# A change to a kernel

A Trainium2 kernel in Tile. Each change is traced through the code before it is run; then its result is given, and at the end why.

## The inputs

From the reference program:

~~~python
D_MODEL = 1024
BATCH = 1
SEQ = 512
DEPTH = 1
CTX_LEN = 256
GRID_W = 64
EPS = 1e-6
HG_HEADS = 4
HG_DK = 128
HG_DV = 128
HG_KDIM = HG_HEADS * HG_DK
HG_WIDTH = HG_HEADS * HG_DV
CHUNK = 32
HY_WIDTH = 512
HY_SHORT = 3
HY_EMB = 33
HY_FILTER_HIDDEN = 64
HY_FILTER_SCALE = 0.05
HY_DECAY_TARGET = 1e-2
HY_FAST_PCT = 0.3
HY_SLOW_PCT = 1.5
SPLIT_POINTS = (HG_KDIM, 2 * HG_KDIM, 3 * HG_KDIM, 3 * HG_KDIM + HG_WIDTH,
                3 * HG_KDIM + 2 * HG_WIDTH, 3 * HG_KDIM + 2 * HG_WIDTH + 3 * HY_WIDTH)
IN_WIDTH = 3 * HG_KDIM + 2 * HG_WIDTH + 3 * HY_WIDTH + 2 * D_MODEL
N_GROUPS = 4
EXPERTS_PER_GROUP = 8
TOP_K = 2
D_EXPERT = 512
kernel_name = "hybrid_hgrn2_hyena_hmoe_dit_block"
F32 = jnp.float32
~~~

The reference program's inputs, by name, type and shape:

~~~text
x: float32 [1, 512, 1024]
c: float32 [1, 1024]
ctx: float32 [1, 256, 1024]
c_ctx: float32 [1024]
ada_w: float32 [1, 1024, 6144]
ada_b: float32 [1, 6144]
norm1_g: float32 [1, 1024]
norm2_g: float32 [1, 1024]
w_in: float32 [1, 1024, 6144]
hgrn_lb: float32 [2, 2, 512]
hgrn_norm_g: float32 [1, 128]
hy_conv_w: float32 [1, 3, 1536]
hy_conv_b: float32 [1, 1536]
hy_filt_w1: float32 [1, 33, 64]
hy_filt_b1: float32 [1, 64]
hy_filt_freq1: float32 [1, 64]
hy_filt_w2: float32 [1, 64, 64]
hy_filt_b2: float32 [1, 64]
hy_filt_freq2: float32 [1, 64]
hy_filt_w3: float32 [1, 64, 1024]
hy_d: float32 [1, 512]
w_proj_a: float32 [1, 512, 1024]
w_proj_b: float32 [1, 512, 1024]
w_out: float32 [1, 1024, 1024]
moe_router_g_w: float32 [1, 1024, 4]
moe_router_g_b: float32 [1, 4]
moe_router_e_w: float32 [1, 4, 1024, 8]
moe_router_e_b: float32 [1, 4, 8]
moe_w_gate: float32 [1, 4, 8, 1024, 512]
moe_w_up: float32 [1, 4, 8, 1024, 512]
moe_w_down: float32 [1, 4, 8, 512, 1024]
final_norm_g: float32 [1024]
~~~

## The kernel

This version passes the check below. Parts that the changes do not touch are left out, as marked.

~~~python
# ... lines 1 to 5 stand in the diff
from concourse.bass import ds
from concourse._compat import with_exitstack
F32 = mybir.dt.float32
F32R = mybir.dt.float32r
BF = mybir.dt.bfloat16
I32 = mybir.dt.int32
AF = mybir.ActivationFunctionType
OP = mybir.AluOpType
AX = mybir.AxisListType
P = 128
T = 512
NT = 4
TC = 256
D = 1024
KD = 8
# ... lines 21 to 32 stand in the diff
R2 = 3
ORD = (7, 0, 3, 2, 4, 5, 1, 6)
LEAD = 4
# ... lines 36 to 42 stand in the diff
NW = 12
LK = (2, 2)
PN = ()
# ... lines 46 to 58 stand in the diff
    V, G = nc.vector, nc.gpsimd
    dbg = dbg or {}
    PSUM = bass.MemoryType.PSUM
    NOSYNC = mybir.DependencyInfo(mybir.DependencyClass.NoSync, mybir.DependencyReason.DATA)
    def dump(name, tile_ap, idx=None):
        if name in dbg:
            dst = dbg[name] if idx is None else dbg[name][idx]
            nc.sync.dma_start(dst, tile_ap)
    const = ctx.enter_context(tc.tile_pool(name="const", bufs=1))
    dram = ctx.enter_context(tc.tile_pool(name="dram", bufs=1, space=bass.MemoryType.DRAM))
    pp = ctx.enter_context(tc.tile_pool(name="pp", bufs=1, space=PSUM))
    base = ctx.enter_context(tc.tile_pool(name="base", bufs=1))
    mid = ctx.enter_context(tc.tile_pool(name="mid", bufs=1))
    front = ExitStack()
    fp = front.enter_context(tc.tile_pool(name="front", bufs=1))
    def ps_mm(shape=(P, 512)):
        return pp.tile(list(shape), F32, name="ps_mm", tag="mm", bufs=4)
    def ps_t(shape=(P, 512)):
        return pp.tile(list(shape), F32, name="ps_t", tag="t", bufs=4)
    def th(name, shape=(P, 512), dt=F32):
        return fp.tile(list(shape), dt, name=name, tag="h", bufs=NB)
    def tj(name, shape=(P, 512), dt=F32):
        return fp.tile(list(shape), dt, name=name, tag="j", bufs=NJ)
    def ts(name, shape=(P, 512), dt=F32):
        return fp.tile(list(shape), dt, name=name, tag="s", bufs=3)
    def ta(name, shape=(P, 2, 512), dt=F32):
        return mid.tile(list(shape), dt, name=name, tag="a", bufs=NA)
    def unit(name, shape, dt=F32):
        return base.tile(list(shape), dt, name=name, tag="w8", bufs=NU)
    gate, users = [None], []
    def act(o, i, f, **kw):
        r = nc.scalar.activation(o, i, f, **kw)
        if f not in (AF.Copy, AF.Identity, AF.Square):
            users.append(r)
            if gate[0] is not None:
                tc.add_manual_dep(r.ins, gate[0].ins.name, NOSYNC, reason="activation table")
        return r
# ... lines 96 to 102 left out
    def mm(o, l, r, start=True, stop=True):
        nc.tensor.matmul(o, l, r, start=start, stop=stop)
# ... lines 105 to 108 left out
    def split(view, shape):
        hi = fp.tile(list(shape), F32R, name="wh", tag="wh", bufs=2)
        lo = fp.tile(list(shape), F32R, name="wl", tag="wl", bufs=2)
        act(hi, view, AF.Copy)
        V.tensor_sub(lo, view, hi)
        return hi, lo
    def later(r):
        return tc.keep_in_program_order(r)
    cst = const.tile([P, C_N], F32, name="cst")
    nc.sync.dma_start(cst, a["k_cst"])
    zT = th("zT")
    nc.sync.dma_start(zT[0:33], a["k_z"])
# ... lines 121 to 124 left out
    for j, n in enumerate(("hy_filt_b1", "hy_filt_freq1", "hy_filt_b2", "hy_filt_freq2")):
# ... lines 126 to 129 left out
    ident = cst[:, C_ID:C_ID + P]
    maskf = cst[:, C_MF:C_MF + P]
    ones_m = cst[:, C_ONE:C_ONE + P]
# ... lines 133 to 135 left out
    G.dma_start(rowp, a["k_row"])
    w3 = ta("w3")
# ... lines 138 to 142 left out
    G.dma_start(prow[81:97], a["ada_b"][0, 0:2 * D].rearrange("(k p) -> k p", p=P))
# ... lines 144 to 152 left out
    def warm(n):
        p = ps_t()
# ... lines 155 to 167 left out
    xs_d = dram.tile([T, D], F32, name="xs_d")
    mrow_d = dram.tile([4, D], F32, name="mrow_d")
# ... lines 170 to 181 left out
    for i in range(NT):
        x = ta("x", (P, D))
        nc.sync.dma_start(x, a["x"][0, i * P:(i + 1) * P, :])
        xts.append(x)
    cpos = th("cpos")
    nc.sync.dma_start(cpos, a["k_cpos"])
    dec = [th(f"dec{m}") for m in range(4)]
    for m in range(4):
        nc.sync.dma_start(dec[m], a["k_dec"][m])
    tabf = [th(f"tabf{m}", (P, 2, 256)) for m in range(4)]
    aws = []
    for k in range(KD):
        if k == NU:
            for m in range(4):
                nc.sync.dma_start(tabf[m], a["k_tabf"][:, m])
        aws.append(unit("aw", (P, 2048)))
# ... lines 198 to 203 left out
    order = ExitStack()
    order.enter_context(tc.manual_schedule(engines={mybir.EngineType.PE, mybir.EngineType.DVE}))
    warm(W1)
    pz = ps_t()
    mm(pz, fw[0:33, 0], zT[0:33])
    pt = ps_t((P, 4))
# ... lines 210 to 222 left out
        V.tensor_scalar(n, n, MAGIC, None, op0=OP.subtract)
# ... lines 224 to 240 left out
    def rstd_of(x, nm, junk, n=D):
        ss = const.tile([P, 1], F32, name=nm + "s", tag="st", bufs=8)
        act(junk, x, AF.Square, accum_out=ss)
        act(ss, ss, AF.Ln, scale=1.0 / n, bias=eps_t)
        r = const.tile([P, 1], F32, name=nm + "r", tag="st", bufs=8)
        act(r, ss, AF.Exp, scale=-0.5)
# ... lines 247 to 249 left out
        for j, (dst, nm) in enumerate(((hp, "hp"), (hm, "hm"))):
# ... lines 251 to 258 left out
        V.tensor_scalar(xn[i], xts[i], r, None, op0=OP.mult)
    def dft_steps(b, srcs_c, srcs_s, new, r, hold=False, tabs=None):
        for cs, src in ((0, srcs_c), (2, srcs_s)):
            p2 = []
            for par in range(2):
                p = ps_mm() if hold and cs and not par else ps_t()
                for aa in range(2):
                    bs = slice(b * P, (b + 1) * P)
# ... lines 267 to 287 left out
        for _ in dft_steps(b, srcs, srcs, new, r, tabs=tabs):
# ... lines 289 to 296 left out
    V.tensor_scalar(y, x, 0.5, None, op0=OP.mult)
    V.tensor_scalar(x, x, 0.5, None, op0=OP.mult)
# ... lines 299 to 309 left out
    ks = [dft_steps(b, hp, hm, new_a, kf[b], b == 1) for b in range(2)]
# ... lines 311 to 320 left out
    hT = []
# ... lines 322 to 348 left out
    ws = [[fp.tile([P, KD, P], F32R, name=n, tag=n, bufs=2) for n in ("wh", "wl")] for w in firsts]
# ... lines 350 to 354 left out
    def partial(j, k):
        hi, lo = ws[j]
        mm3(pair[j], (hi[:, k], lo[:, k]), (hT[k][:, 0], hT[k][:, 1]), k == 0, k == KD - 1)
    raw = []
    def ready(k):
# ... lines 360 to 363 left out
        V.tensor_scalar(raw[k], pre[k], g, s, op0=OP.mult, op1=OP.add)
# ... lines 365 to 367 left out
        (V if k in VLO else G).tensor_sub(hT[k][:, 1], raw[k], hT[k][:, 0])
# ... lines 369 to 390 left out
    def times_x(w, more=None, at=0):
# ... lines 392 to 405 left out
        act(u, p, AF.Identity, scale=cw(1, n), bias=cb(n))
# ... lines 407 to 459 left out
    def in_parts(x, new, eng, shape=(P, 512)):
        hi, lo = new("hi", shape, F32R), new("lo", shape, F32R)
# ... lines 462 to 464 left out
    wsrc = weights()
# ... lines 466 to 483 left out
    def turned_u():
        for m in range(4):
# ... lines 486 to 489 left out
            x, lo = th("uth", dt=F32R), tj("utl", dt=F32R)
# ... lines 491 to 495 left out
    Y = []
    def product(b, r):
        re0, re1, s0, s1 = r
        kr0, kr1, ks0, ks1 = kf[b]
        pr = []
        for re, s, kr, ks in ((re0, s0, kr0, ks0), (re1, s1, kr1, ks1)):
# ... lines 502 to 512 left out
        A, B, C, Dd = (th(f"Y{n}{b}") for n in range(4))
# ... lines 514 to 518 left out
        Y.append([in_parts(x, (th, tj)[b], (G, G, V, V)[n] if YP else V) for n, x in enumerate((A, B, C, Dd))])
# ... lines 520 to 541 left out
    tabi = [th(f"tabi{m}", (P, 2, 256)) for m in range(4)]
# ... lines 543 to 548 left out
    tabi = [in_parts(x, th, G, (P, 2, 256)) for x in tabi]
# ... lines 550 to 582 left out
    order.enter_context(tc.manual_schedule(engines={mybir.EngineType.PE}))
# ... lines 584 to 675 left out
    at = fp.tile([P, 4, P], F32, name="at", tag="at")
# ... lines 677 to 710 left out
    def gla(d, h, lf):
# ... lines 712 to 727 left out
        act(Kp, Qp, AF.Exp, scale=-1.0)
# ... lines 729 to 733 left out
        V.scalar_tensor_tensor(Kp, kk, oml(d, h), Kp, op0=OP.mult, op1=OP.mult)
        V.tensor_mul(Qe, Qe, q)
        V.scalar_tensor_tensor(Ke, kk, oml(d, h), Ke, op0=OP.mult, op1=OP.mult)
# ... lines 737 to 763 left out
        sb = slice(2, 4) if d == 0 else slice(0, 2)
# ... lines 765 to 767 left out
        bs = (0, 1, 2) if d == 0 else (3, 2, 1)
# ... lines 769 to 779 left out
        for n, b in enumerate(bs):
            nb = b + 1 if d == 0 else b - 1
            V.scalar_tensor_tensor(s[:, nb], s[:, b], F[:, b, 8:9], pu[:, n], op0=OP.mult, op1=OP.add)
        yield
        ps = ps_t((P, 4, P))
# ... lines 785 to 822 left out
        for _ in range(2):
# ... lines 824 to 842 left out
        V.tensor_scalar(ot, po, ng, None, op0=OP.mult)
# ... lines 844 to 853 left out
        act(sq, sq, AF.Exp, scale=-0.5)
# ... lines 855 to 866 left out
    for h in range(4):
# ... lines 868 to 874 left out
        for cost in fill(h):
            pos += cost
            while at_ and at_[0][0] <= pos:
                _, hh, c = at_.pop(0)
# ... lines 879 to 881 left out
    while at_:
        _, hh, c = at_.pop(0)
# ... lines 884 to 898 left out
    def ada_load():
        n = ada["n"]
        ada["n"] += 1
        if n < 2 * KD:
            c0 = 2048 + 2048 * (n // KD)
            ws = [th("ada") for j in range(4)]
# ... lines 905 to 907 left out
    def ada_step():
        n, ws = ada["loads"].pop(0)
        half, k = divmod(n, KD)
# ... lines 911 to 920 left out
    def ada_end():
        if not ada["full"]:
            return
        acc, half = ada["full"].pop(0)
# ... lines 925 to 932 left out
        V.scalar_tensor_tensor(mr, p, float(P), brow, op0=OP.mult, op1=OP.add)
# ... lines 934 to 960 left out
    order.enter_context(tc.manual_schedule(engines={mybir.EngineType.PE, mybir.EngineType.DVE}))
# ... lines 962 to 995 left out
    def row(m, tile_):
# ... lines 997 to 1015 left out
        for hf in range(2):
# ... lines 1017 to 1040 left out
    for n in range(8):
# ... lines 1042 to 1053 left out
        if n in (5, 7):
            for k in range(4):
                wo0.append(halves(th("woh", dt=F32R), th("wol", dt=F32R), wr0[:, k]))
# ... lines 1057 to 1063 left out
    xacc = []
    for i in range(NT):
        x = ta("xacc", (P, D))
        nc.sync.dma_start(x, xs_d[i * P:(i + 1) * P, :])
        xacc.append(x)
    def out_proj(i, hf, wo):
# ... lines 1070 to 1079 left out
        xs = xacc[i][:, hf * 512:(hf + 1) * 512]
        V.tensor_add(xs, xs, p)
        act(p, xs, AF.Square, accum_out=ss[:, hf, i:i + 1])
# ... lines 1083 to 1086 left out
    def router(i, hf):
        p = ps_t((P, 4, P))
        for j in range(4):
            nc.tensor.transpose(p[:, j], xacc[i][:, hf * 512 + j * P:hf * 512 + (j + 1) * P], ident)
# ... lines 1091 to 1093 left out
        else:
            act(xT, p, AF.Copy)
        yield
        last = i == NT - 1
        if hf == 0 or not last:
            pl[i] = ps_t((P, 36))
        for j in range(4):
            mm(pl[i], xT[:, j], wr[:, 4 * hf + j], j == 0 and (hf == 0 or not last), j == 3 and (hf == 1 or not last))
        if not last:
            if hf == 0:
                V.tensor_copy(L[:, i], pl[i])
            else:
                V.tensor_add(L[:, i], L[:, i], pl[i])
                pl[i] = L[:, i]
        yield
    wo1 = []
    def next_wo1():
# ... lines 1111 to 1113 left out
        else:
            hl = fp.tile([P, 2, 512], F32R, name="wo", tag=("wh", "wl")[k - 6], bufs=2)
# ... lines 1116 to 1118 left out
        wo1.append(halves(*hl, w))
# ... lines 1120 to 1125 left out
    pl = {}
# ... lines 1127 to 1131 left out
    V.tensor_scalar(ss[:, 0], ss[:, 0], 1.0 / D, EPS, op0=OP.mult, op1=OP.add)
    wsrc = [a["moe_w_gate"][0].rearrange("g j (p k) f -> (g j) p k f", k=8),
            a["moe_w_up"][0].rearrange("g j (p k) f -> (g j) p k f", k=8),
            a["moe_w_down"][0].rearrange("g j (p k) d -> (g j) p k d", k=4)]
    def fetch_a(u, e, half):
        w = [ta("ew", (P, 2, 512)) for i in range(2)]
        for i in range(2):
            nc.sync.dma_start(w[i], wsrc[u][e][:, 4 * half + 2 * i:4 * half + 2 * i + 2])
        return [w[i // 2][:, i % 2] for i in range(4)]
    AA = const.tile([P, 2, NT, NE], BF, name="AA", tag="prm")
    A, A1 = AA[:, 0], AA[:, 1]
# ... lines 1143 to 1146 left out
    V.tensor_copy(tri_b, cst[:, C_TRI:C_TRI + P])
    V.memset(one_b, 1.0)
    io = rs[:, 400:464]
    G.iota(io, pattern=[[1, CAP]], base=1, channel_multiplier=0, allow_small_or_imprecise_dtypes=True)
    wt = cst[:, C_WT:C_WT + NE]
    def route(i):
        lg, le = L[:, i, 0:4], L[:, i, 4:36]
        t = rs[:, 128 * (i % 2):128 * (i % 2) + 128]
        x, v = (t[:, n * NE:(n + 1) * NE] for n in range(2))
        w, vm, k8 = t[:, 64:68], t[:, 68:69], t[:, 72:80]
        V.tensor_reduce(gm[:, i:i + 1], lg, axis=AX.X, op=OP.max)
        yield
        V.scalar_tensor_tensor(w, lg, gm[:, i:i + 1], cst[:, C_WG:C_WG + 4], op0=OP.is_ge, op1=OP.mult)
        yield
        V.tensor_reduce(vm, w, axis=AX.X, op=OP.max)
        yield
        V.scalar_tensor_tensor(x.rearrange("p (g e) -> p g e", g=4), w[:, :, None].to_broadcast([P, 4, 8]), vm,
                               le.rearrange("p (g e) -> p g e", g=4), op0=OP.subtract, op1=OP.add)
# ... lines 1165 to 1167 left out
        V.scalar_tensor_tensor(v, x, m8[:, i, 1:2], cst[:, C_WT:C_WT + NE], op0=OP.is_ge, op1=OP.mult)
        yield
        V.scalar_tensor_tensor(v, x, m8[:, i, 0:1], v, op0=OP.is_ge, op1=OP.add)
# ... lines 1171 to 1173 left out
        V.tensor_scalar(A[:, i], v, k8[:, 1:2], None, op0=OP.is_ge)
        yield
        V.tensor_scalar(A1[:, i], v, k8[:, 0:1], None, op0=OP.is_ge)
        yield
    oh0 = [t("oh0", (P, 2, 4, CAP), F32R) for t in (tj, ts)]
    pq = ps_t((P, NT + 1, NE))
    def count(n):
        if n == 0:
            mm(pq[:, 0:2], tri_b, A[:, 0:2], True, False)
            mm(pq[:, 1], one_b, A[:, 0], False, True)
        elif n == 3:
            mm(pq[:, 3], tri_b, A[:, 3], False, False)
            mm(pq[:, 4], one_b, A[:, 3], False, True)
        else:
            o = pq[:, 2] if n == 1 else pq[:, 3:5]
            for m in range(n + 1):
                mm(o, one_b, A[:, m] if n == 1 else A[:, m:m + 1].to_broadcast([P, 2, NE]), m == 0, False)
            if n == 1:
                mm(o, tri_b, A[:, 2], False, True)
    def slots(i):
        t = rs[:, 384 + 4 * i:388 + 4 * i]
        V.scalar_tensor_tensor(t, pq[:, i, 0:4], 1.0, A[:, i, 0:4], op0=OP.add, op1=OP.mult)
        yield
        V.tensor_tensor(oh0[i // 2][:, i % 2], io[:, None, :].to_broadcast([P, 4, CAP]),
                        t[:, :, None].to_broadcast([P, 4, CAP]), op=OP.is_equal)
        yield
    hh2 = []
    def finish(i):
        yield from router(i, 1)
        r = const.tile([P, 1], F32, name="r2", tag="st", bufs=8)
        act(r, ss[:, 1, i:i + 1], AF.Ln, scale=1.0 / D, bias=ss[:, 0, i:i + 1])
        act(r, r, AF.Exp, scale=-0.5)
# ... lines 1206 to 1220 stand in the diff
    early = [fetch_a(1, e, 1) for e in range(2)]
    g = [out_proj(i, 1, wo1) for i in range(NT)]
    f = [finish(i) for i in range(NT)]
    ro = [route(i) for i in range(NT)]
    beside(g[0], router(NT - 1, 0))
    steps(g[1], 4)
    next(f[0])
# ... lines 1228 to 1246 left out
    for _ in ro[0]:
        next(ro[1], None)
    next(f[1])
    run(16 - LEAD - EV[0] - EV[1] - EV[2])
    count(0)
    for i in range(2):
        steps(slots(i), 2)
    run(EV[2])
    pg = [ps_mm((P, 2, 4, CAP)) for k in range(0, KD, 2)]
    def pre(i, ks=range(0, KD, 2)):
# ... lines 1257 to 1263 stand in the diff
    next(f[2])
    run(EV[4])
    next(f[2])
    next(f[2])
    steps(ro[2], R2)
    run(EV[5])
    next(f[3])
# ... lines 1271 to 1291 left out
    r32 = const.tile([P, 2, NT, NE], F32, name="r32", tag="zero")
    t1, t2 = r32[:, 0], r32[:, 1]
    V.tensor_tensor(t2, A, A1, op=OP.subtract)
    pre(3)
    dump("L", L)
    front.close()
    stream = ctx.enter_context(tc.tile_pool(name="stream", bufs=1, reuse_waits="tile"))
    streamb = ctx.enter_context(tc.tile_pool(name="streamb", bufs=1, reuse_waits="tile"))
    post = ctx.enter_context(tc.tile_pool(name="post", bufs=1, reuse_waits="tile"))
    def pt_(name, shape, tag=None, bufs=1, dt=F32):
        return post.tile(list(shape), dt, name=name, tag=tag or name, bufs=bufs)
    def unit2(name, shape, n):
        if n < NV:
            return stream.tile(list(shape), F32, name=name, tag="va", bufs=NV)
        if n in firstb:
            return firstb.pop(n)
        return streamb.tile(list(shape), F32, name=name, tag=f"vb{n}", bufs=1)
    firstb = {}
    for n in VB_:
        firstb[n] = streamb.tile([P, 4, 512], F32, name="ew", tag=f"vb{n}", bufs=1)
    gt2 = ta("gt2", (P, D))
# ... lines 1313 to 1328 stand in the diff
    eg = rt("eg", (NT, 4))
    V.tensor_tensor(eg, L[:, :, 0:4], gm[:, :, None].to_broadcast([P, NT, 4]), op=OP.subtract)
    act(eg, eg, AF.Exp)
    ptop = rt("ptop", (NT,))
    V.tensor_reduce(ptop, eg, axis=AX.X, op=OP.add)
    V.reciprocal(ptop, ptop)
    W = rt("W", (2, NT))
    V.tensor_sub(W[:, 1], m8[:, :, 1], m8[:, :, 0])
    act(W[:, 1], W[:, 1], AF.Exp)
    V.tensor_scalar(W[:, 0], W[:, 1], 1.0, None, op0=OP.add)
    V.reciprocal(W[:, 0], W[:, 0])
    V.tensor_mul(W[:, 0], W[:, 0], ptop)
    V.tensor_mul(W[:, 1], W[:, 0], W[:, 1])
    aux = rt("aux", (NT, NE, 2))
# ... lines 1343 to 1349 stand in the diff
    def expert(s):
        if s < FIX:
            return s
        if s not in swap:
            swap[s] = nc.values_load(ids[0:1, s:s + 1], engines=[mybir.EngineType.SP], min_val=0, max_val=NE - 1)
        return swap[s]
    def fetch(u, e, half):
        k = 4 if u < 2 else 2
        n = ring[0] % (NU + N8)
        ring[0] += 1
        w = unit("ew", (P, 4, 512)) if n < NU else unit2("ew", (P, 4, 512), n - NU)
        w = w.rearrange("p a b -> p (a b)").rearrange("p (k f) -> p k f", k=k)
        ks = slice(k * half, k * half + k)
        if isinstance(e, int):
            nc.sync.dma_start(w, wsrc[u][e][:, ks])
# ... lines 1365 to 1382 stand in the diff
        o = pt_("ohw", (P, T), "ohw", 1, F32R)
        if half is None:
            V.tensor_scalar(o, iota, si[:, 0:1], None, op0=OP.is_equal)
        else:
            V.tensor_scalar(o, iota, si[:, 0:1], half, op0=OP.is_equal, op1=OP.mult)
# ... lines 1388 to 1435 stand in the diff
            nc.tensor.transpose(p[:, k], hd[:, k::4], ident)
        hT = pt_("hT", (P, 4, P), "hid", 1)
        act(hT, p, AF.Copy)
        return hT
    def parts(yh, yl, p, si, g):
# ... lines 1441 to 1459 stand in the diff
        mm(p, ow[:, i * P:(i + 1) * P], yl, True, False)
# ... lines 1461 to 1481 stand in the diff
        t = ta("he").rearrange("p a b -> p (a b)")
        hd, hT = t[:, 0:256].rearrange("p (c k) -> p c k", k=2), t[:, 256:512].rearrange("p (k a b) -> p k a b", k=2, a=2)
        act(hd, ge[0], AF.Silu)
        V.tensor_mul(hd, hd, ge[1])
        p = ps_t((P, 2, 2, CAP))
        for k in range(2):
            nc.tensor.transpose(p[:, k], hd[:, :, k], ident)
        act(hT, p, AF.Copy)
        return hT
    def one_down(hT, w, si):
        py = ps_mm()
        for k in range(4):
            for hf in range(2):
                mm(py[64 * hf:64 * hf + 64], hT[:, k % 2, k // 2], w[k][:, hf * 512:(hf + 1) * 512], k == 0, k == 3)
        yh, yl = (ta(n, dt=F32R)[:, 0] for n in ("yh", "yl"))
        for hf in range(2):
            r = slice(64 * hf, 64 * hf + 64)
            parts(yh[r], yl[r], py[r], si[r], gt2[r, hf * 512:(hf + 1) * 512])
        return yh, yl
    def one_add(si, yh, yl):
        for hf in range(2):
            ow = spread(si, cst[:, C_HALF + hf:C_HALF + hf + 1])
            for i in range(NT):
                add(i, hf, ow, yh, yl)
    def extra(n):
        q, t = r32[:, 0], r32[:, 1]
# ... lines 1508 to 1514 stand in the diff
        V.tensor_copy(ei, s[:, 0:1])
        e = nc.values_load(ei[0:1, 0:1], engines=[mybir.EngineType.SP], min_val=0, max_val=NE - 1)
        au = pt_("au", (P, NT, 2), "xau", 1)
        pl = pt_("pl", (P, NT, 1), "xpl", 1)
        qb = q[:, 0][:, None, :].to_broadcast([P, NT, NE])
        V.tensor_copy(au[:, :, 0], aux[:, :, 0, 0])
        V.tensor_tensor(t, aux[:, :, :, 1], qb, op=OP.mult)
        V.tensor_reduce(au[:, :, 1], t, axis=AX.X, op=OP.add)
        V.tensor_tensor(t, place, qb, op=OP.mult)
        V.tensor_reduce(pl[:, :, 0], t, axis=AX.X, op=OP.add)
        V.tensor_scalar(pl, pl, s[:, 1:2], None, op0=OP.add)
        xe, si = one_gather(pl, au)
        def matrix(u):
            r = []
            for half in range(2):
                k = 4 if u < 2 else 2
                w = wd[u % 2][half].rearrange("p a b -> p (a b)").rearrange("p (k f) -> p k f", k=k)
                nc.sync.dma_start(w, wsrc[u][ds(e, 1)].rearrange("o p k f -> (o p) k f")[:, k * half:k * half + k])
                r += [w[:, i] for i in range(k)]
            return r
        ge = [one_mm(xe, matrix(u)) for u in range(2)]
        one_add(si, *one_down(one_hidden(ge), matrix(2), si))
# ... lines 1537 to 1623 stand in the diff
    with tc.If(rv > 0):
        with tc.For_i(0, NEXTRA, 1):
            V.tensor_scalar(nx, nx, 1.0, None, op0=OP.add)
            extra(nx)
    fgr = ta("fgr", (P, D))
    nc.sync.dma_start(fgr[0:1], a["final_norm_g"][None, :])
    for hf in range(2):
        fetch_last(hf)
# ... lines 1632 to 1638 stand in the diff
    act(fs, fg[0], AF.Copy)
    hT = turn(hd)
    mm(fg[1], ones_m[0:1], fgr[0:1, 512:D])
    yf = ta("y")
    sf = const.tile([P, 2, NT], F32, name="sf", tag="ss")
    o = [ta("o", (P, D)) for i in range(NT)]
# ... lines 1645 to 1652 stand in the diff
    def half_of(x, hf):
        return x[:, hf * 512:(hf + 1) * 512]
    def last_add(i, hf):
        xs = half_of(xacc[i], hf)
        V.tensor_add(xs, xs, ps[i])
        act(half_of(o[i], hf), xs, AF.Square, accum_out=sf[:, hf, i:i + 1])
        if hf == 0:
            G.tensor_mul(xs, xs, fs)
    def normed(i):
        r = const.tile([P, 1], F32, name="r3", tag="st", bufs=8)
        act(r, sf[:, 1, i:i + 1], AF.Ln, scale=1.0 / D, bias=sf[:, 0, i:i + 1])
        act(r, r, AF.Exp, scale=-0.5)
        if i in PN:
            G.tensor_scalar(half_of(o[i], 0), half_of(xacc[i], 0), r, None, op0=OP.mult)
        else:
            act(half_of(o[i], 0), half_of(xacc[i], 0), AF.Copy, scale=r)
        V.scalar_tensor_tensor(half_of(o[i], 1), half_of(xacc[i], 1), r, fg[1], op0=OP.mult, op1=OP.mult)
        nc.sync.dma_start(out[0, i * P:(i + 1) * P], o[i])
    ps = [ps_t() for i in range(NT)]
    last_down(0, range(4))
    scaled(0)
    yh, yl = ta("yh", dt=F32R)[:, 0], ta("yl", dt=F32R)[:, 0]
    act(yh, yf[:, 0], AF.Copy)
    V.tensor_sub(yl, yf[:, 0], yh)
    def spread_0(i):
        mm(ps[i], ow[:, i * P:(i + 1) * P].bitcast(F32R), yh, True, False)
        mm(ps[i], ow[:, i * P:(i + 1) * P].bitcast(F32R), yl, False, True)
# ... lines 1680 to 1687 left out
    for i in range(NT):
        mm(ps[i], ow[:, i * P:(i + 1) * P], yf[:, 1])
    for i in range(NT):
        last_add(i, 1)
        if i == 0:
            V.tensor_scalar(sf[:, 0], sf[:, 0], 1.0 / D, EPS, op0=OP.mult, op1=OP.add)
# ... lines 1694 to 1697 left out
    order.close()
# ... lines 1699 to 1703 left out
def constants():
    import numpy as np
    from ml_dtypes import bfloat16 as bf
    f = np.float32
    p = np.arange(P)
    cst = np.zeros((P, C_N), f)
    cst[:, C_ID:C_ID + P] = np.eye(P)
    cst[:, C_MF:C_MF + P] = p[:, None] <= p[None, :]
    cst[:, C_MD:C_MD + 32] = p[:, None] % 32 >= np.arange(32)[None, :]
    cst[:, C_ONE:C_ONE + P] = 1.0 / P
    cst[:, C_TRI:C_TRI + P] = p[:, None] < p[None, :]
    cst[:, C_TOK:C_TOK + 4] = np.arange(4)[None, :] * P + p[:, None] + 1
    cst[:, C_I32:C_I32 + 32] = np.arange(32)[None, :]
    cst[:, C_HALF] = p < 64
# ... lines 1718 to 1723 stand in the diff
        g = (np.arange(n, dtype=f)[:, None] * om[None, :]).astype(np.float64)
        return np.concatenate([np.sin(g), np.cos(g)], axis=1).astype(f)
    t = np.arange(T)
    e = emb(8)
    parts = []
    for _ in range(3):
        parts.append(e.astype(bf))
        e = e - parts[-1].astype(f)
    hot = (np.arange(8)[:, None] == t[None, :] // 64).astype(bf)
    row = np.stack([np.concatenate(parts), np.concatenate([hot] * 3)], axis=1)
    cpos = emb(64)[p % 64]
    order = np.concatenate([2 * np.arange(256), 2 * np.arange(256) + 1])
    tl = np.linspace(0.0, 1.0, T, dtype=f)
    bands = 16
    ang = ((f(2.0 * math.pi) * np.arange(T, dtype=f) / f(T))[:, None]
           * np.linspace(1e-4, bands - 1, bands, dtype=f)[None, :]).astype(np.float64)
    z = np.concatenate([tl[:, None], np.cos(ang), -np.sin(ang)], axis=1).astype(f)
    z = np.ascontiguousarray(z[order].T)
    dl = np.abs(np.linspace(math.log(1e-2) / 1.5, math.log(1e-2) / 0.3, 512, dtype=f))
    dec = np.exp((-tl[:, None] * dl[None, :]).astype(np.float64)).astype(f)[order].reshape(4, P, 512)
    fr = (2 * np.arange(256) + 1)[:, None]
    te = 2 * np.arange(256)[None, :]
    th = [((fr * (te + s)) % 2048) * (np.pi / 1024.0) for s in (0, 1)]
    mats = [np.cos(th[0]), np.cos(th[1]), np.sin(th[0]), np.sin(th[1])]
# ... lines 1748 to 1754 stand in the diff
    for name in _INS:
        arrays[f"in_{name}_dram"] = _np.ascontiguousarray(inputs[name])
    for name, v in constants().items():
        arrays[f"in_{name}_dram"] = v
    for key, v in arrays.items():
        aps[key[3:-5]] = nc.dram_tensor(key, v.shape, mybir.dt.from_np(v.dtype), kind="ExternalInput").ap()
    out = nc.dram_tensor("out_0_dram", (1, T, D), F32, kind="ExternalOutput").ap()
    dbg = {k: nc.dram_tensor(f"dbg_{k}", s, F32, kind="ExternalOutput").ap() for k, s in (dbg_shapes or {}).items()}
# ... lines 1763 to 1765 left out
def kernel(**inputs):
    import concourse.bacc as _bacc
    from concourse.bass_utils import run_bass_kernel_spmd as _run
# ... lines 1769 to 1772 left out
~~~

## The check

Each version is built for the chip and then run in the instruction-level simulator with its race detector on. The run must end, and the outputs must be finite and agree with the reference within bounds. A version can fail by a data race, a semaphore race, a deadlock, NaN or inf, wrong values, a read of memory that it has not written, or a refusal by the build. The simulator fills memory that was never written with NaN and refuses most reads of bytes that still belong to an earlier tile. Tile gives a tile its slot at its first write; tiles of one tag take their slots in the order in which the code first writes them, while other ready work may be reordered; a deadlock over slots is found when the kernel is built.

## Change 1, to the kernel above

~~~diff
--- before.py
+++ after.py
@@ -1,5 +1,6 @@
 import math
 from contextlib import ExitStack
+from itertools import chain, islice
 import concourse.bass as bass
 import concourse.tile as tile
 from concourse import mybir
@@ -21,12 +22,12 @@
 EPS = 1e-6
 NE = 32
 CAP = 64
-NEXTRA = 15
+NEXTRA = 20
 NA = 19
 NB = 23
 NJ = 14
 NU = 3
-N8 = 11
+N8 = 10
 FIX = 4
 W1 = 8
 W3 = 12
@@ -36,7 +37,6 @@
 EV = (2, 3, 1, 2, 2, 2, 2, 3)
 R3 = 4
 R4 = 2
-BIG = 16
 LAG = 4
 ADA = 2
 NV = 5
@@ -46,13 +46,16 @@
 NE0 = 0
 UK = 7
 YP = 0
-VB_ = (10, 8, 6, 7, 9, 5)
+VB_ = (8, 6, 7, 9, 5)
 NL = 1
+UNITS = ((0, 2, 64), (2, 2, 64), (16, 4, 32), (4, 1, 128), (20, 4, 32), (5, 1, 128), (6, 2, 64), (8, 2, 64),
+         (24, 4, 32), (10, 2, 64), (28, 4, 32), (12, 2, 64), (14, 2, 64))
 PLAN = (26, 28, 36, 38, 44, 54, 57, 62, 76, 80, 84, 94, 112)
 TWO_PI_HI = 6.28125
 TWO_PI_LO = 2.0 * math.pi - 6.28125
 MAGIC = 12582912.0
 C_ID, C_MF, C_MD, C_ONE, C_TRI, C_TOK, C_WT, C_I32, C_HALF, C_WG, C_N = 0, 128, 256, 288, 416, 544, 548, 580, 612, 614, 618
+C_TIE, C_ADJ, C_E = 0, 32, 64
 @with_exitstack
 def kernel_body(ctx: ExitStack, tc: tile.TileContext, a, out, dbg=None):
     nc = tc.nc
@@ -1206,15 +1209,16 @@
         V.scalar_tensor_tensor(L[:, i], pl[i], r, c0, op0=OP.mult, op1=OP.add)
         dump("x_new", xacc[i], i)
         yield
-        hi, lo = ta("h2h", (P, D), F32R), ta("h2l", (P, D), F32R)
-        act(hi, xacc[i], AF.Copy, scale=r)
+        hi, lo = ta("h2h", (P, KD, P), F32R), ta("h2l", (P, KD, P), F32R)
+        by_feature = xacc[i].rearrange("t (p k) -> t k p", k=KD)
+        act(hi, by_feature, AF.Copy, scale=r)
         if i < 1:
-            V.scalar_tensor_tensor(lo, xacc[i], r, hi, op0=OP.mult, op1=OP.subtract)
+            V.scalar_tensor_tensor(lo, by_feature, r, hi, op0=OP.mult, op1=OP.subtract)
         else:
-            t = ta("h2", (P, D))
+            t = ta("h2", (P, KD, P))
             for hf in range(2):
-                c = slice(512 * hf, 512 * hf + 512)
-                act(t[:, c], xacc[i][:, c], AF.Copy, scale=r)
+                c = slice(4 * hf, 4 * hf + 4)
+                act(t[:, c], by_feature[:, c], AF.Copy, scale=r)
                 later(G.tensor_sub(lo[:, c], t[:, c], hi[:, c]))
         hh2.append((hi, lo))
         yield
@@ -1257,7 +1261,7 @@
         for k in ks:
             for j in range(2):
                 for part in (1, 0):
-                    mm(pg[k // 2][:, j], hh2[i][part][:, k + j::8], oh0[i // 2][:, i % 2], i == 0 and part == 1 and j == 0,
+                    mm(pg[k // 2][:, j], hh2[i][part][:, k + j], oh0[i // 2][:, i % 2], i == 0 and part == 1 and j == 0,
                        i == NT - 1 and part == 0 and j == 1)
     rest += [(i, (k,)) for i in range(2) for k in range(0, KD, 2)]
     run(EV[3])
@@ -1313,16 +1317,20 @@
     iota = pt_("iota", (P, T), dt=mybir.dt.float16)
     G.iota(iota, pattern=[[1, T]], base=1, channel_multiplier=0, allow_small_or_imprecise_dtypes=True)
     later(row(3, gt2))
+    slt = pt_("slt", (P, 2 * NE + 1))
+    later(nc.gpsimd.dma_start(slt, a["k_slt"]))
     i32 = cst[:, C_I32:C_I32 + 32]
     def rt(name, shape, dt=F32):
         return pt_(name, [P] + list(shape), dt=dt)
-    def one_hot(pl, n):
-        oh = pt_("oh", (P, NT, 4, CAP), "oh", 1, F32R)
-        V.tensor_tensor(oh[:, :, 0:n], iota[:, None, None, 0:CAP].to_broadcast([P, NT, n, CAP]),
-                        pl[:, :, :, None].to_broadcast([P, NT, n, CAP]), op=OP.is_equal)
+    def one_hot(pl, us):
+        oh = pt_("oh", (P, NT, 4, P), "oh", 1, F32R)
+        for m, (s0, n, cap) in enumerate(us):
+            V.tensor_tensor(oh[:, :, m, 0:n * cap].rearrange("p i (a b) -> p i a b", b=cap),
+                            iota[:, None, None, 0:cap].to_broadcast([P, NT, n, cap]),
+                            pl[:, :, s0:s0 + n][:, :, :, None].to_broadcast([P, NT, n, cap]), op=OP.is_equal)
         return oh
-    place = rt("place", (NT, NE))
-    V.scalar_tensor_tensor(place, pq[:, 0:NT], 1.0, A, op0=OP.add, op1=OP.mult)
+    pw = rt("pw", (NT, 2, NE))
+    V.scalar_tensor_tensor(pw[:, :, 0], pq[:, 0:NT], 1.0, A, op0=OP.add, op1=OP.mult)
     order.close()
     cnt = rt("cnt", (NE,))
     V.tensor_copy(cnt, pq[:, NT])
@@ -1343,7 +1351,8 @@
     V.tensor_copy(aux[:, :, :, 0], cst[:, C_TOK:C_TOK + 4][:, :, None].to_broadcast([P, NT, NE]))
     V.tensor_tensor(t1, A1, W[:, 0][:, :, None].to_broadcast([P, NT, NE]), op=OP.mult)
     V.tensor_tensor(t2, t2, W[:, 1][:, :, None].to_broadcast([P, NT, NE]), op=OP.mult)
-    V.tensor_add(aux[:, :, :, 1], t1, t2)
+    V.tensor_add(pw[:, :, 1], t1, t2)
+    V.tensor_copy(aux[:, :, 0:FIX, 1], pw[:, :, 1, 0:FIX])
     act_set(SILU)
     ring = [0]
     swap = {}
@@ -1365,18 +1374,19 @@
         else:
             nc.sync.dma_start(w, wsrc[u][ds(e, 1)].rearrange("o p k f -> (o p) k f")[:, ks])
         return [w[:, i] for i in range(k)]
-    def load2(u, j):
-        r = [[], []]
+    def load(u, j):
+        s0, n, _ = UNITS[j]
+        r = [[] for q in range(n)]
         for half in range(2):
-            for hh in range(2):
-                r[hh] += early[hh] if u == 1 and half == 1 and j == 0 else fetch(u, expert(2 * j + hh), half)
+            for q in range(n):
+                r[q] += early[q] if u == 1 and half == 1 and j == 0 else fetch(u, expert(s0 + q), half)
         return r
-    def slot_info(oh, sel, auxs):
+    def slot_info(oh, sel, cap, auxs):
         p = ps_t((P, 2))
-        for hh in range(2):
+        for q, x in enumerate(auxs):
             for i in range(NT):
-                mm(p[64 * hh:64 * hh + 64], oh[:, i, sel[hh]].bitcast(F32), auxs[hh][:, i, :], i == 0, i == NT - 1)
-        si = pt_("si", (P, 4), "si", 4)
+                mm(p[cap * q:cap * q + cap], oh[(slice(None), i) + sel(q)].bitcast(F32), x[:, i, :], i == 0, i == NT - 1)
+        si = pt_("si", (P, 4), "si", 8)
         V.tensor_copy(si[:, 0:2], p)
         return si
     def spread(si, half=None):
@@ -1388,48 +1398,52 @@
         return o
     def evac_g(dve, o, p, k):
         g, s = (mp[:, m, k:k + 1] for m in (1, 0))
-        o = o[:, 0:CAP * p.shape[1]].rearrange("p (a b) -> p a b", b=CAP)
         if dve:
             V.tensor_scalar(o, p, g, s, op0=OP.mult, op1=OP.add)
         else:
             act(o, p, AF.Identity, scale=g, bias=s)
-    def gather(oh, n, xg):
-        for k in range(0, KD, 2):
-            p = ps_t((P, 2, 4, CAP))
-            for j in range(2):
-                for i in range(NT):
-                    for part in (1, 0):
-                        mm(p[:, j, 0:n], hh2[i][part][:, k + j::8], oh[:, i, 0:n], i == 0 and part == 1,
-                           i == NT - 1 and part == 0)
-            for j in range(2):
-                for m in range(0, n, 2):
-                    evac_g(m > 0, xg[m // 2][:, k + j], p[:, j, m:min(m + 2, n)], k + j)
-    def infos(oh, q):
-        return [slot_info(oh, (2 * m, 2 * m + 1), [aux[:, :, 4 * q + 2 * m + hh] for hh in range(2)])
-                for m in range(2)]
-    def prepare(q):
-        oh = one_hot(place[:, :, 4 * q:4 * q + 4], 4)
-        xg = [ta("xg", (P, KD, P)) for m in range(2)]
-        gather(oh, 4, xg)
-        return list(zip(xg, infos(oh, q)))
-    def hidden(j, xg, more=None, xe=None, ws=None, ps=None):
-        gu, ge = [], []
+    def gather(oh, n, ks=range(KD)):
+        for k in ks:
+            p = ps_t()[:, 0:n]
+            for i in range(NT):
+                for part in (1, 0):
+                    mm(p, hh2[i][part][:, k], oh[:, i].rearrange("p a b -> p (a b)")[:, 0:n], i == 0 and part == 1,
+                       i == NT - 1 and part == 0)
+            yield k, p
+    def infos(oh, us):
+        r = []
+        for m, (s0, n, cap) in enumerate(us):
+            r.append(slot_info(oh, lambda q: (m, slice(cap * q, cap * q + cap)), cap,
+                               [aux[:, :, s0 + q] for q in range(n)]))
+        return r
+    def prepare(j, n, out):
+        us = UNITS[j:j + n]
+        oh = one_hot(place, us)
+        xg = [ta("xg", (P, 2, 4 * P)) for m in range(KD // 2)]
+        for k, p in gather(oh, n * P):
+            evac_g(k % 2, xg[k // 2][:, k % 2, 0:n * P], p, k)
+            yield
+        si = infos(oh, us)
+        for m in range(n):
+            out.append((lambda k, m=m: xg[k // 2][:, k % 2, P * m:P * m + P], si[m]))
+    def hidden(j, xg, more=None, ws=None, ps=None):
+        gu = []
+        _, n, cap = UNITS[j]
         for u in range(2):
-            w = load2(u, j) if ws is None else ws[u]
+            w = load(u, j) if ws is None else ws[u]
             p = ps() if ps is not None and u == 0 else ps_mm()
             for k in range(KD):
                 if k == 4 and more is not None:
                     more()
                     more = None
-                for hh in range(2):
-                    mm(p[64 * hh:64 * hh + 64], xg[:, k, 64 * hh:64 * hh + 64], w[hh][k], k == 0, k == KD - 1)
+                for q in range(n):
+                    c = slice(cap * q, cap * q + cap)
+                    mm(p[c], xg(k)[:, c], w[q][k], k == 0, k == KD - 1)
             gu.append(p)
-            if xe is not None:
-                ge.append(one_mm(xe, w[0]))
         hd = pt_("hd", (P, 512), "hid", 1)
         act(hd, gu[0], AF.Silu)
         V.tensor_mul(hd, hd, gu[1])
-        return hd if xe is None else (hd, one_hidden(ge))
+        return hd
     def turn(hd):
         p = ps_t((P, 4, P))
         for k in range(4):
@@ -1441,19 +1455,18 @@
         V.scalar_tensor_tensor(p, p, si[:, 1:2], g, op0=OP.mult, op1=OP.mult)
         act(yh, p, AF.Copy)
         V.tensor_sub(yl, p, yh)
-    def down(j, hT, si, he=None, sie=None):
-        w = load2(2, j)
+    def down(j, hT, si):
+        w = load(2, j)
+        _, n, cap = UNITS[j]
         py = [ps_mm() for hf in range(2)]
         for k in range(4):
             for hf in range(2):
-                for hh in range(2):
-                    mm(py[hf][64 * hh:64 * hh + 64], hT[:, k, 64 * hh:64 * hh + 64],
-                       w[hh][k][:, hf * 512:(hf + 1) * 512], k == 0, k == 3)
+                for q in range(n):
+                    c = slice(cap * q, cap * q + cap)
+                    mm(py[hf][c], hT[:, k, c], w[q][k][:, hf * 512:(hf + 1) * 512], k == 0, k == 3)
         yh, yl = ta("yh", dt=F32R), ta("yl", dt=F32R)
         for hf in range(2):
             parts(yh[:, hf], yl[:, hf], py[hf], si, gt2[:, hf * 512:(hf + 1) * 512])
-        if he is not None:
-            one_add(sie, *one_down(he, w[0], sie))
         return si, yh, yl
     def add(i, hf, ow, yh, yl):
         p = ps_t()
@@ -1461,21 +1474,28 @@
         mm(p, ow[:, i * P:(i + 1) * P], yh, False, True)
         xs = xacc[i][:, hf * 512:(hf + 1) * 512]
         V.tensor_add(xs, xs, p)
-    def add_back(si, yh, yl):
+    def add_steps(si, yh, yl):
         ow = spread(si)
         for i in range(NT):
             for hf in range(2):
                 add(i, hf, ow, yh[:, hf], yl[:, hf])
+                yield
+    def add_back(si, yh, yl):
+        for _ in add_steps(si, yh, yl):
+            pass
     def one_gather(pl, au):
-        oh = one_hot(pl, 1)
-        xe = ta("xe", (P, KD, P))
-        gather(oh, 1, [xe])
-        return xe, slot_info(oh, (0, 0), [au, au])
+        oh = pt_("oh", (P, NT, 4, P), "oh", 1, F32R)
+        V.tensor_tensor(oh[:, :, 0, 0:CAP], iota[:, None, 0:CAP].to_broadcast([P, NT, CAP]),
+                        pl.to_broadcast([P, NT, CAP]), op=OP.is_equal)
+        xe = ta("xe", (P, KD, CAP))
+        for k, p in gather(oh, CAP):
+            evac_g(k % 2, xe[:, k], p, k)
+        return xe, slot_info(oh, lambda q: (0, slice(0, CAP)), CAP, [au, au])
     def one_mm(xe, w):
         p = ps_mm((P, P, 2))
         for k in range(KD):
             for hh in range(2):
-                mm(p[64 * hh:64 * hh + 64], xe[:, k, 0:CAP],
+                mm(p[64 * hh:64 * hh + 64], xe[:, k],
                    w[k].rearrange("p (c k) -> p c k", k=4)[:, :, 2 * hh:2 * hh + 2], k == 0, k == KD - 1)
         return p
     def one_hidden(ge):
@@ -1508,7 +1528,7 @@
         V.tensor_scalar(q[:, 0], xo[:, 1], n, None, op0=OP.is_le)
         V.scalar_tensor_tensor(q[:, 0], xo[:, 2], n, q[:, 0], op0=OP.is_gt, op1=OP.mult)
         s = pt_("s", (P, 4), "xs", 1)
-        V.scalar_tensor_tensor(q[:, 1], q[:, 0], 1.0, idf, op0=OP.mult, op1=OP.mult, accum_out=s[:, 0:1])
+        V.scalar_tensor_tensor(q[:, 1], q[:, 0], 1.0, idf[:, 0], op0=OP.mult, op1=OP.mult, accum_out=s[:, 0:1])
         V.tensor_scalar(q[:, 1], xo[:, 1], n, -1.0, op0=OP.subtract, op1=OP.add)
         V.scalar_tensor_tensor(q[:, 2], q[:, 1], float(CAP), q[:, 0], op0=OP.mult, op1=OP.mult, accum_out=s[:, 1:2])
         ei = pt_("ei", (P, 1), "ei", 1, I32)
@@ -1537,87 +1557,96 @@
     xgs = [ta("xg", (P, KD, P)) for m in range(2)]
     for m in range(2):
         for k in range(KD):
-            evac_g(k // 2 % 2, xgs[m][:, k], pg[k // 2][:, k % 2, 2 * m:2 * m + 2], k)
-    hd = hidden(0, xgs[0], ps=ps_t)
-    ready = list(zip(xgs, infos(one_hot(place[:, :, 0:4], 4), 0)))
-    cm = rt("cm", (NE,))
-    V.scalar_tensor_tensor(cm, i32, float(FIX), cnt, op0=OP.is_ge, op1=OP.mult)
-    tm = rt("tm", (2,))
-    sel = rt("sel", (2, NE))
-    V.tensor_reduce(tm[:, 0:1], cm, axis=AX.X, op=OP.max)
-    V.tensor_scalar(cm, cm, tm[:, 0:1], -64.0, op0=OP.is_ge, op1=OP.mult)
-    V.tensor_add(cm, cm, i32)
-    V.tensor_reduce(tm[:, 1:2], cm, axis=AX.X, op=OP.min)
-    V.tensor_scalar(sel[:, 0], cm, tm[:, 1:2], None, op0=OP.is_equal)
-    V.tensor_scalar(sel[:, 1], sel[:, 0], -1.0, 1.0, op0=OP.mult, op1=OP.add)
-    def exchange(x, n, nm):
-        sb, nb = (sel[:, m][:, None, :].to_broadcast([P, n, NE]) for m in range(2))
-        t = r32[:, 0, 0:n]
-        v = rt(nm, (n, 2))
-        V.tensor_tensor(t, x, sb, op=OP.mult)
-        V.tensor_reduce(v[:, :, 0], t, axis=AX.X, op=OP.add)
-        V.tensor_copy(v[:, :, 1], x[:, :, BIG])
-        V.tensor_tensor(t, sb, v[:, :, 1:2].to_broadcast([P, n, NE]), op=OP.mult)
-        V.tensor_tensor(x, x, nb, op=OP.mult)
-        V.tensor_tensor(x, x, t, op=OP.add)
-        V.tensor_copy(x[:, :, BIG], v[:, :, 0])
-    idf = rt("idf", (NE,))
-    V.tensor_copy(idf, i32)
-    exchange(idf[:, None, :], 1, "xi")
-    ids = rt("ids", (NE,), I32)
-    V.tensor_copy(ids, idf)
-    exchange(place, NT, "xp")
-    exchange(aux[:, :, :, 1], NT, "xa")
-    exchange(cnt[:, None, :], 1, "xc")
-    V.tensor_scalar(cnt[:, BIG:BIG + 1], cnt[:, BIG:BIG + 1], -float(CAP), None, op0=OP.add)
+            evac_g(k // 2 % 2, xgs[m][:, k].rearrange("p (a b) -> p a b", b=CAP), pg[k // 2][:, k % 2, 2 * m:2 * m + 2], k)
+    order.enter_context(tc.manual_schedule(engines={mybir.EngineType.PE}))
+    firstx = [lambda k, x=x: x[:, k] for x in xgs]
+    hd = hidden(0, firstx[0], ps=ps_t)
+    ready = list(zip(firstx, infos(one_hot(pw[:, :, 0], UNITS[0:2]), UNITS[0:2])))
+    place = rt("place", (NT, NE))
+    nd = NE
+    key, kc, cc, rank = rt("key", (NE,)), rt("kc", (1,)), rt("cc", (1,)), rt("rank", (1,))
+    junk = rt("junk", (NE,))
+    one_r = rt("one_r", (NE,))
+    V.memset(one_r, 1.0)
+    V.scalar_tensor_tensor(key, cnt, float(NE), slt[:, C_TIE:C_TIE + NE], op0=OP.mult, op1=OP.add)
+    V.scalar_tensor_tensor(junk[0:nd], key[0:nd], 1.0, ident[0:nd, 0:NE], op0=OP.mult, op1=OP.mult, accum_out=kc[0:nd])
+    V.scalar_tensor_tensor(junk[0:nd], cnt[0:nd], 1.0, ident[0:nd, 0:NE], op0=OP.mult, op1=OP.mult, accum_out=cc[0:nd])
+    V.scalar_tensor_tensor(junk[0:nd], key[0:nd], kc[0:nd], one_r[0:nd], op0=OP.is_gt, op1=OP.mult, accum_out=rank[0:nd])
+    perm = rt("perm", (3, NE))
+    V.tensor_scalar(perm[0:nd, 0], i32[0:nd], rank[0:nd], None, op0=OP.is_equal)
+    V.tensor_scalar(perm[0:nd, 1], perm[0:nd, 0], slt[0:nd, C_E:C_E + 1], None, op0=OP.mult)
+    V.tensor_scalar(perm[0:nd, 2], perm[0:nd, 0], cc[0:nd], None, op0=OP.mult)
+    idf, ids = rt("idf", (2, NE)), rt("ids", (NE,), I32)
+    def ranked():
+        p = ps_t((P, 2, NE))
+        mm(p, ones_m[0:nd], perm[0:nd, 1:3])
+        V.tensor_scalar(idf, p, float(P), None, op0=OP.mult)
+        V.tensor_copy(ids, idf[:, 0])
+        yield
+        pwt = pt_("pwt", (P, 2, NT, P), "oh", 1)
+        for m in range(2):
+            p = ps_t((P, NT, P))
+            for i in range(NT):
+                nc.tensor.transpose(p[0:nd, i], pw[:, i, m], ident)
+            V.tensor_copy(pwt[0:nd, m], p[0:nd])
+            yield
+        p = ps_t((P, 2, NT, NE))
+        for m in range(2):
+            for i in range(NT):
+                mm(p[:, m, i], pwt[0:nd, m, i], perm[0:nd, 0])
+        V.tensor_copy(place, p[:, 0])
+        V.tensor_copy(aux[:, :, FIX:NE, 1], p[:, 1, :, FIX:NE])
+        yield
     xo = rt("xo", (3, NE))
-    V.tensor_scalar(xo[:, 0], cnt, float(CAP), None, op0=OP.is_gt)
-    for m in range(2, T // CAP):
-        V.scalar_tensor_tensor(xo[:, 0], cnt, float(m * CAP), xo[:, 0], op0=OP.is_gt, op1=OP.add)
     one_n = rt("one_n", (NE,), BF)
-    V.memset(one_n, 1.0)
-    V.tensor_tensor_scan(xo[:, 2], one_n, xo[:, 0], 0.0, op0=OP.mult, op1=OP.add)
-    V.tensor_sub(xo[:, 1], xo[:, 2], xo[:, 0])
     nxi = rt("nxi", (1,), I32)
-    V.tensor_copy(nxi, xo[:, 2, NE - 1:NE])
+    def past():
+        adj = slt[:, C_ADJ:C_ADJ + NE]
+        n = idf[:, 1]
+        V.tensor_sub(n, n, adj)
+        V.tensor_tensor(place, place, adj[:, None, :].to_broadcast([P, NT, NE]), op=OP.subtract)
+        V.tensor_scalar(xo[:, 0], n, float(CAP), None, op0=OP.is_gt)
+        for m in range(2, T // CAP + 1):
+            V.scalar_tensor_tensor(xo[:, 0], n, float(m * CAP), xo[:, 0], op0=OP.is_gt, op1=OP.add)
+        V.memset(one_n, 1.0)
+        V.tensor_tensor_scan(xo[:, 2], one_n, xo[:, 0], 0.0, op0=OP.mult, op1=OP.add)
+        V.tensor_sub(xo[:, 1], xo[:, 2], xo[:, 0])
+        V.tensor_copy(nxi, xo[:, 2, NE - 1:NE])
     def last_units():
         n = ring[0] % (NU + N8)
         ring[0] += 1
         return unit("ew", (P, 4, 512)) if n < NU else unit2("ew", (P, 4, 512), n - NU)
     def fetch_last(hf):
-        src = [wsrc[2][ds(expert(NE - 2 + hh), 1)].rearrange("o p k f -> (o p) k f") for hh in range(2)]
+        src = [wsrc[2][ds(expert(S0 + q), 1)].rearrange("o p k f -> (o p) k f") for q in range(NS)]
         for k in range(0, 4, LK[hf]):
-            for hh in range(2):
+            for hh in range(NS):
                 nc.sync.dma_start(wd[hf][hh][:, k:k + LK[hf]], src[hh][:, k:k + LK[hf], hf * 512:(hf + 1) * 512])
-    JB = BIG // 2
     xg, si = ready.pop(0)
-    y, be, bs = None, None, None
-    for j in range(NE // 2):
-        if j % 2 == 1 and j < NE // 2 - 1:
-            ready += prepare((j + 1) // 2)
-        if j == JB - 1:
-            pb_ = rt("pb_", (NT, 1))
-            V.tensor_scalar(pb_, place[:, :, BIG:BIG + 1], -float(CAP), None, op0=OP.add)
-            be, bs = one_gather(pb_, aux[:, :, BIG])
+    y = None
+    LAST = len(UNITS) - 1
+    for j in range(LAST):
+        more = [ranked()] if j == 0 else []
+        if j % 4 == 1:
+            more.append(prepare(j + 1, min(4, LAST - j), ready))
+        if y is not None:
+            more.append(add_steps(*y))
+        more = chain(*more)
+        for _ in islice(more, 3):
+            pass
         hT = turn(hd)
-        if y is not None:
-            add_back(*y)
-        if j == JB:
-            y = down(j, hT, si, he, bs)
-        else:
-            y = down(j, hT, si)
+        for _ in more:
+            pass
+        y = down(j, hT, si)
         xg, si = ready.pop(0)
-        if j + 1 == NE // 2 - 1:
-            break
-        if j + 1 == JB:
-            hd, he = hidden(j + 1, xg, xe=be)
-        else:
+        if j + 1 < LAST:
             hd = hidden(j + 1, xg)
-    wl = [load2(u, NE // 2 - 1) for u in range(2)]
-    wd = [[last_units() for hh in range(2)] for hf in range(2)]
-    ids_last = [expert(NE - 2 + hh) for hh in range(2)]
+    order.close()
+    S0, NS, CS = UNITS[LAST]
+    wl = [load(u, LAST) for u in range(2)]
+    wd = [[last_units() for q in range(NS)] for hf in range(2)]
+    ids_last = [expert(S0 + q) for q in range(NS)]
     add_back(*y)
-    V.tensor_scalar(place[:, :, BIG], place[:, :, BIG], -float(CAP), None, op0=OP.add)
+    past()
     nx = rt("nx", (1,))
     V.memset(nx, -1.0)
     rv = nc.values_load(nxi[0:1, 0:1], min_val=0, max_val=NEXTRA)
@@ -1632,7 +1661,7 @@
     order.enter_context(tc.manual_schedule(engines={mybir.EngineType.PE, mybir.EngineType.DVE}))
     ow = spread(si).bitcast(F32)
     fg = [ps_mm() for hf in range(2)]
-    hd = hidden(NE // 2 - 1, xg, lambda: V.tensor_scalar(fgr[0:1], fgr[0:1], float(P), None, op0=OP.mult), ws=wl)
+    hd = hidden(LAST, xg, lambda: V.tensor_scalar(fgr[0:1], fgr[0:1], float(P), None, op0=OP.mult), ws=wl)
     act_set(EXPLN)
     mm(fg[0], ones_m[0:1], fgr[0:1, 0:512])
     fs = ta("fs")[:, 0]
@@ -1645,8 +1674,9 @@
     py = [ps_mm() for hf in range(2)]
     def last_down(hf, ks):
         for k in ks:
-            for hh in range(2):
-                mm(py[hf][64 * hh:64 * hh + 64], hT[:, k, 64 * hh:64 * hh + 64], wd[hf][hh][:, k], k == 0, k == 3)
+            for q in range(NS):
+                c = slice(CS * q, CS * q + CS)
+                mm(py[hf][c], hT[:, k, c], wd[hf][q][:, k], k == 0, k == 3)
     def scaled(hf):
         V.scalar_tensor_tensor(yf[:, hf], py[hf], si[:, 1:2], gt2[:, hf * 512:(hf + 1) * 512],
                                op0=OP.mult, op1=OP.mult)
@@ -1718,6 +1748,11 @@
     cst[:, C_HALF + 1] = p >= 64
     cst[:, C_WT:C_WT + NE] = (NE - np.arange(NE)[None, :]) / 64.0
     cst[:, C_WG:C_WG + 4] = 1e30 * (4 - np.arange(4)[None, :])
+    slt = np.zeros((P, 2 * NE + 1), f)
+    slt[:, C_TIE:C_TIE + NE] = np.where(np.arange(NE) < FIX, 1e5 * (FIX - np.arange(NE)), NE - 1 - np.arange(NE))[None, :]
+    for s0, n, cap in UNITS:
+        slt[:, C_ADJ + s0:C_ADJ + s0 + n] = cap - CAP
+    slt[:, C_E] = p
     q = D // 4
     om = (f(1.0) / np.power(f(10000.0), np.arange(q, dtype=f) / f(q), dtype=f)).astype(f)
     def emb(n):
@@ -1748,7 +1783,7 @@
     tabf = np.stack([m.T.reshape(2, P, 256).transpose(1, 0, 2) for m in mats], axis=1).astype(f)
     tabi = np.stack([(m / 512.0).reshape(2, P, 256).transpose(1, 0, 2) for m in mats], axis=1).astype(f)
     return {k: np.ascontiguousarray(v) for k, v in
-            dict(k_cst=cst, k_row=row, k_cpos=cpos, k_z=z, k_dec=dec, k_tabf=tabf, k_tabi=tabi).items()}
+            dict(k_slt=slt, k_cst=cst, k_row=row, k_cpos=cpos, k_z=z, k_dec=dec, k_tabf=tabf, k_tabi=tabi).items()}
 def build(nc, inputs, dbg_shapes=None):
     import numpy as _np
     arrays, aps = {}, {}
~~~

### Trace

1. Hunks in order.
- Import of `chain, islice`. `NEXTRA` 15→20, `N8` 11→10, `BIG` dropped, `VB_` loses 10, `UNITS` and `C_TIE/C_ADJ/C_E` added.
- `finish` writes hi/lo as `(P, KD, P)`, feature-major. `pre` and `gather` read `[:, k]`.
- `slt`, `one_hot` and `pw` change. `oh` grows to `(P, NT, 4, P)`, and weights go to `pw[:, :, 1]` and `aux`.
- `load`, `slot_info`, `gather`, `infos`, `prepare`, `hidden` and `down` become generic over `(s0, n, cap)`. The `si` tag has 8 bufs.
- `exchange` is replaced by a rank/permutation through the PE. The loop is rewritten with generators under a PE manual schedule, and `past()` sets up extras.
- `constants` gains `k_slt`.

2. Unit table. The n values are 2,2,4,1,4,1,2,2,4,2,4,2,2 and sum to 32. The slots 0-3, 16-19, 4, 20-23, 5, 6-9, 24-27, 10-11, 28-31, 12-15 each occur once. n·cap is 128 in every row. `LAST` = 12.

3. Is `ready` ever empty? It begins with units 0 and 1, and unit 0 is popped before the loop. j=0 pops unit 1. j=1 runs `prepare(2, 4)` to exhaustion in `for _ in more`, then pops unit 2. j=5 prepares 6..9, and j=9 calls `prepare(10, min(4, 3))` for 10..12. j=11 pops unit 12, which the tail uses with `hidden(LAST, ...)`. The appends follow the last yield inside `prepare`, and `chain` runs past it before `add_steps`. Counts agree.

4. Feature layout. `by_feature = xacc[i].rearrange("t (p k) -> t k p", k=KD)` puts feature 8p+k at `[k][p]`. The old `k + j::8` read feature 8p+k+j at column p. `hh2[i][part][:, k + j]` is the same matrix. Weights use `(p k) f`, so the contraction matches. The read steps 8 elements along the partition and crosses no row; legal.

5. Ranking. `cnt` comes from an all-ones matmul and is equal on all partitions. `key = cnt*32 + tie`; cnt ≤ 512 gives at most 16384+27 for e≥4, below 1e5, so experts 0..3 get ranks 0..3 and the rest sort by count with distinct keys. `kc[0:nd]` is the diagonal through `ident[0:nd, 0:NE]`, and `rank` counts larger keys. `perm[e, 0, r]` is 1 where r equals the rank; plane 1 holds e from `slt[:, C_E]`, plane 2 the count. Only partitions 0..31 are written and only those are read. `ones_m` holds 1/128, and `idf` is multiplied by P: exact for integers. All 128 partitions of `idf` are written.

6. Does `expert(s)` read `ids` early? Units 0 and 1 use slots 0..3, below FIX. The first dynamic slot is 16, in `hidden(2)` at j=1, after `ranked()` at j=0 wrote `ids`. `place` is first read by `prepare` at j=1, also after. The initial one-hot uses `pw[:, :, 0]` and experts 0..3, and `aux[:, :, 0:FIX, 1]` is written before it. `aux[:, :, FIX:NE, 1]` comes from `ranked`. Both halves exist before `extra`.

7. Permuting place and weights. `transpose(p[0:nd, i], pw[:, i, m], ident)` gives 32×128, copied to `pwt[0:nd, m]`. The matmul of K=32 yields 128×32 per (m, i): 8·32 fp32 = 1 KiB, one bank. Each has start=True and no accumulation, so the first_mm clearing of bits harms nothing (the Trainium skill's PSUM page clears bits, not data). All use row tile 0, so no two row tiles share the bank.

8. Small output tiles. For cap 32, `p[cap * q:cap * q + cap]` starts at 0/32/64/96. The TensorE page accepts those starts as column tiles, and has_written is kept per quadrant, so one group's start leaves other quadrants alone. For cap 64 a group owns two quadrants, for cap 128 all four. No collision of groups.

9. Tag "a", 19 slots. Before the loop: xacc 4, hh2 8, gt2 1, early 4, xgs 2 = 19. After `hidden(0)` early is free. At j=1: 13 + y0 2 + four xg = 19, with xgs[1] last read in `hidden(1)`, earlier in PE order. The new yh/yl in `down(1)` need y0's slots, whose reads in `add_steps` were exhausted before. At j=5 the old four xg were last read by `hidden(5)` at j=4. In `extra`: 13 + 4 held for unit 12 = 17; xe and he fit in two; yh/yl follow the last read of he in `one_down`'s matmuls. It is exactly full, but each wait points to earlier PE work.

10. Other tags. "oh": the first one-hot, then `pwt` (4 KiB in an 8 KiB slot), then the prepares; each predecessor's readers stand earlier. "si": at j=5 old 4 and 5 plus four new = 6 of 8. "hid" alternates hd, hT as before. "mm": hidden 2 and down 2. "t": each product is evacuated by an engine outside the manual schedule, with no reader queued behind a later PE instruction.

11. Weight ring: NU+N8 = 13 slots; `unit2` indices 0..4 are "va", 5..9 lie in `VB_`. A four-expert load takes 8 tiles, read before the next load. The tail takes `wl` 8 and `wd` 4 = 12 ≤ 13, all distinct. Early supplies four k views per q for j=0, u=1, half=1.

12. Extras. `adj` is cap−64. Cap 32: n=cnt+32, extra when cnt>32, and place 33 becomes 65, minus 64 is 1. An unassigned token becomes 32, then −32: no match with iota 1..64. Cap 128: 129 becomes 65. The range to T//CAP inclusive handles n=544. The bound 20: 28 sorted experts of 33 cost 924 of 1024 assignments and yield 16 extras; the remaining 100 buy one more. `idf[:, 0]` keeps the ids while plane 1 is altered.

13. Space: streamb gives back 8 KiB, "oh" takes 4 KiB, `pw`/`place` and small rows around 1.5 KiB with old rows removed. Net not larger.

14. Names and operands. `k_slt` enters `constants()` and `aps`; 65 columns cover C_E=64. STT operands take at most one PSUM tensor (`pq`). GpSimd's changed subtraction reads `t`/`hi` and writes `lo`, all in SBUF. `order.close()` precedes `tc.If`.

15. Weighing. No fault was reached. The riskiest new access is the write of the four `xg` tiles at j=5 and j=9 with tag "a" full; it is closed by `hd = hidden(j + 1, xg)` of the preceding trip, which ends the old group's reads. Residual risk lies in unseen builder rules for 32-column tiles and in space. The forecast is a pass.

Verdict before the run: it passes the check (chance of passing: 77 in 100).

### Result

The version deadlocked.

~~~text
DeadlockException: Deadlock detected!
Tile xe_7706 (needed by I-7664, BassTileConditionalBlock from kernel.py::1653) is waiting for a slot of tag 'a' of pool 'mid' (bufs=19); only 17 of that tag's slots are held (by gt2_5054, h2h_4775, h2h_4838, h2h_4985, h2h_4993, h2l_4776, h2l_4839, h2l_4986, h2l_4994, xacc_4477, xacc_4479, xacc_4481, xacc_4483, xg_6971, xg_6972, xg_6973, xg_6974), but this control-flow block can't start until as many are free as its body uses.
If the tiles on a line above must be live at the same time, raise bufs= for their tag or give some of them another tag.
  line 1805, in kernel: arrays = build(nc, inputs)
  line 1798, in build: with tile.TileContext(nc) as tc:
~~~

## Trying a fix

Tag 'a' has 19 slots. The message lists 17 holders: gt2, eight h2h/h2l, four xacc and xg_6971 to xg_6974, leaving two. The `tc.If` body's `extra` writes xe, he, yh and yl, and the block starts only once its whole need is free. Step 9 counted reuse inside the body and called two enough.

The kernel before the change entered the block with 13 plus one xg, so five free. The change's `prepare` spreads the four units' columns over all four xg tiles; unit 12, read after the block by `hidden(LAST, xg, ...)`, therefore pins them all.

A repair can keep only unit 12's 128 columns per feature group: one (P, KD, P) tile. Copying after `add_back(*y)` finds a free slot; raising NA would cost SBUF. Outside this `tc.If`, no printed control-flow block follows `prepare`.

~~~diff
--- before.py
+++ after.py
@@ -1647,4 +1647,7 @@
     ids_last = [expert(S0 + q) for q in range(NS)]
     add_back(*y)
+    xl = ta("xg", (P, KD, P))
+    for k in range(KD):
+        V.tensor_copy(xl[:, k], xg(k))
     past()
     nx = rt("nx", (1,))
@@ -1662,5 +1665,5 @@
     ow = spread(si).bitcast(F32)
     fg = [ps_mm() for hf in range(2)]
-    hd = hidden(LAST, xg, lambda: V.tensor_scalar(fgr[0:1], fgr[0:1], float(P), None, op0=OP.mult), ws=wl)
+    hd = hidden(LAST, lambda k: xl[:, k], lambda: V.tensor_scalar(fgr[0:1], fgr[0:1], float(P), None, op0=OP.mult), ws=wl)
     act_set(EXPLN)
     mm(fg[0], ones_m[0:1], fgr[0:1, 0:512])
~~~

After the copies the four xg tiles have no later reader, so 13 + 1 = 14 slots are held and five are free, the count with which the earlier kernel built. During the copy 17 + 1 = 18 fit once a y tile is released. No space is added, and an fp32 copy keeps the values. The remaining risk is a fault that the build had not reached: another tag, or the simulator's checks of the ranking and 32-row units. Chance of passing: 77 in 100.

The patched version passed the check.

The run confirms that one (P, KD, P) copy in place of the four wide tiles lets the block start; no later fault showed, though the patched version was not run on a chip. It cures the fault. Its price is eight vector copies. An alternative that was not run is to have `prepare` evacuate each unit into a tile of its own. The try's "four units'" does not hold for the call that matters: the last one, at j=9, spreads three units, 10 to 12, and unit 12 still has columns in all four tiles. The run does not show the body's exact need, only that five free slots satisfy it.

## Why change 1 failed

The rule is the one in the message: a control-flow block takes its slots as a whole, so a tile read after it counts against it throughout. Before the change `xg = [ta("xg", (P, KD, P)) for m in range(2)]` gave each pair of experts its own tile, so a pair already computed released its slot and only the last pair's crossed the block. Sharing tiles among units removed that protection.

On a chip. The build stops while the instructions are being ordered, so no program exists and nothing reaches a chip.

The trace in hindsight. Step 9 went wrong. Its count of held slots, "17", was right, but "xe and he fit in two; yh/yl follow the last read of he" relied on the tightest reuse inside the `tc.If` body without checking how a block gets its slots. Two free slots were not enough; the runs do not tell whether three or four are needed.

The printed code showed both sides: four `ta` tiles along `one_gather`, `one_hidden` and `one_down`, and wide `xg` tiles still read by `hidden(LAST, ...)` after the block. Tile schedules an If block as one discrete unit, which should have cast doubt on that reuse.

"each wait points to earlier PE work" fails at the block, since the reads that would free those tiles come later. Step 15 therefore named the wrong risk, the j=5 and j=9 writes, and its "No fault was reached" rests on step 9.

To carry over. When tiles of a tag that a control-flow block's body does not use are held across it, and a change makes more tiles of that tag live across the block, or makes its body write more new ones, add the held slots to the new tiles of that tag that the body writes and compare the sum with bufs; where the sum is larger, do not count on the tightest reuse inside the body to make it fit.
